# A change to a kernel

A Trainium2 kernel in Tile for eight cores. Each change is traced through the code before it is run; then its result is given, and at the end why.

## The inputs

From the reference program:

~~~python
D_MODEL = 1024
BATCH = 1
SEQ = 256
DEPTH = 2
GRID_W = 64
CTX_LEN = 256
HEAD_DIM = D_MODEL // 16
FNET_GROUPS = 4
FNET_GROUP_DIM = D_MODEL // 8
FNET_WIDTH = FNET_GROUPS * FNET_GROUP_DIM
RET_HEADS = 4
RET_QK_DIM = HEAD_DIM
RET_V_DIM = 2 * HEAD_DIM
RET_CHUNK = 128
EVEN_SPLITS = (FNET_WIDTH,
               FNET_WIDTH + RET_HEADS * RET_QK_DIM,
               FNET_WIDTH + 2 * RET_HEADS * RET_QK_DIM,
               FNET_WIDTH + 2 * RET_HEADS * RET_QK_DIM + RET_HEADS * RET_V_DIM)
EVEN_IN_WIDTH = FNET_WIDTH + 2 * RET_HEADS * RET_QK_DIM + 2 * RET_HEADS * RET_V_DIM
EVEN_OUT_WIDTH = FNET_WIDTH + RET_HEADS * RET_V_DIM
DIFF_HEADS = 8
DIFF_V_DIM = 2 * HEAD_DIM
ODD_IN_WIDTH = 3 * DIFF_HEADS * 2 * HEAD_DIM
ODD_OUT_WIDTH = DIFF_HEADS * DIFF_V_DIM
Q_BLOCK = 128
ROPE_BASE = 10000.0
FFN_DIM = 256 * ((8 * D_MODEL // 3 + 255) // 256)
N_EXPERTS = 8
TOP_K = 2
EXPERT_DIM = 7 * D_MODEL // 2
N_MOD = 6
EPS = 1e-6
~~~

The reference program's inputs, by name, type and shape, before any split over the cores:

~~~text
x: bfloat16 [1, 256, 1024]
c: bfloat16 [1, 1024]
ctx: bfloat16 [1, 256, 1024]
c_ctx: bfloat16 [1024]
w_mod: bfloat16 [2, 1024, 6144]
b_mod: bfloat16 [2, 6144]
w_in_even: bfloat16 [1, 1024, 2048]
w_out_even: bfloat16 [1, 1024, 1024]
ret_decay_fwd: bfloat16 [1, 4]
ret_decay_bwd: bfloat16 [1, 4]
ffn_w1: bfloat16 [1, 1024, 2816]
ffn_w3: bfloat16 [1, 1024, 2816]
ffn_w2: bfloat16 [1, 2816, 1024]
w_in_odd: bfloat16 [1, 1024, 3072]
w_out_odd: bfloat16 [1, 1024, 1024]
q_norm_gain: bfloat16 [1, 64]
k_norm_gain: bfloat16 [1, 64]
lambda_q1: bfloat16 [1, 64]
lambda_k1: bfloat16 [1, 64]
lambda_q2: bfloat16 [1, 64]
lambda_k2: bfloat16 [1, 64]
subln_gain: bfloat16 [1, 128]
w_router: bfloat16 [1, 1024, 8]
moe_w1: bfloat16 [1, 8, 1024, 3584]
moe_w3: bfloat16 [1, 8, 1024, 3584]
moe_w2: bfloat16 [1, 8, 3584, 1024]
~~~

## The kernel

This version passes the check below. Parts that the changes do not touch are left out, as marked.

~~~python
import numpy as np
import ml_dtypes
import concourse.bass as bass
from concourse import mybir
BF = mybir.dt.bfloat16
F32 = mybir.dt.float32
HF = mybir.dt.float16
I32 = mybir.dt.int32
ACT = mybir.ActivationFunctionType
OP = mybir.AluOpType
AX = mybir.AxisListType
G8 = [list(range(8))]
ALL = ("core_a", "core_b", "hbm")
EPS = 1e-6
LAM_INIT = 0.8 - 0.6 * float(np.exp(-0.3 * 1))
def input_shard_spec():
    return {
        "w_mod": (None, None, ALL),
# ... lines 19 to 21 left out
        "ffn_w3": (None, None, ALL),
# ... lines 23 to 60 left out
def kernel(tc, ins, outs):
    nc = tc.nc
    pid = nc.partition_id()
    head = pid // 2
    role = pid % 2
# ... lines 66 to 73 left out
    class Block:
        def __init__(self, outs_, n):
            self.cm = tc.collective(replica_groups=G8, shared_outs=outs_, sems=n)
            self.cc = self.cm.__enter__()
            self.left = list(self.cc.sems)
        def send(self, out, in_, **pat):
            r_ = self.left.pop(0)
            inc = self.cc.remote_dma_broadcast_einops(out, in_, remote_sem=r_, **pat)
            self.cc.wait_inc(r_, inc, acquire=[out])
        def gather(self, out, in_):
            self.send(out, in_, repeat="R p f -> S p R f")
        def shuffle(self, out, in_):
            self.send(out, in_, rearrange="R p S f -> S p R f")
        def end(self):
            self.cm.__exit__(None, None, None)
    def allgather(out, in_):
# ... lines 90 to 92 left out
    V, P = nc.vector, nc.gpsimd
# ... lines 94 to 101 left out
    S, T = InOrder(nc.scalar), InOrder(nc.tensor)
    SILU, LNEXP = "silu_and_others", "natural_log_exp_and_others"
    D_ = nc.sync.dma_start
    def gate(after, loads):
        for out, in_ in loads:
            i = D_(out=out, in_=in_)
            tc.add_manual_dep(i.ins, after.ins.name, mybir.DependencyInfo(mybir.DependencyClass.Sync, mybir.DependencyReason.DATA), reason="load window")
    with tc.sbuf_pool(name="keep", bufs=1) as keep, tc.sbuf_pool(name="moe13", bufs=1) as m13:
        kt = lambda ap: ap.rearrange("(kt p) n -> p kt n", p=128)
# ... lines 111 to 113 left out
        identb = bft[:, 0:128]
        upper = bft[:, 128:256]
        identf = fpt[:]
        rel = bft[:, 1536:2048]
        iota = bft[:, 2048:2304]
        onesb = keep.tile([128, 128], BF, name="onesb")
        V.memset(onesb[:], 1.0)
        identh = keep.tile([128, 128], HF, name="identh")
        epsb = keep.tile([128, 1], F32, name="epsb")
        V.memset(epsb[:], EPS)
        mods = keep.tile([128, 2, 8, 12], F32, name="mods")
        own = keep.tile([128, 2, 6, 2], F32, name="own")
        xT = keep.tile([128, 512], F32, name="xT")
# ... lines 127 to 138 left out
        for e, w, nme in ((0, mw1, "moe_w1"), (0, mw3, "moe_w3"), (1, mw1, "moe_w1")):
            src = kt(ins[nme][0, e])
            for k in range(8):
                resident.append((w[e][:, k:k + 1, :], src[:, k:k + 1, :]))
        def take(n):
            return [resident.pop(0) for _ in range(min(n, len(resident)))]
        def modview(l):
            return mods[:, l].rearrange("p r (t s) -> p (r t) s", s=2).rearrange("p (j d) s -> p j d s", j=6)
# ... lines 147 to 149 left out
        with tc.sbuf_pool(name="early", bufs=1) as E, tc.psum_pool(name="pse", bufs=1) as PS:
            NB = {"tr": 2, "mm": 4, "st": 1}
            def ps(tag, shape=[128, 512], dt=F32):
                return PS.tile(shape, dt, tag=tag, bufs=NB[tag], name=tag)
            we = kt(ins["w_in_even"][0])
            cc16 = E.tile([16, 128], BF, name="cc16")
            bm = E.tile([1, 2, 768], BF, name="bm", tag="bq")
            xn = E.tile([128, 4, 1024], BF, name="xn", tag="A")
            wm0 = E.tile([128, 8, 768], BF, name="wm0", tag="wm")
            wi = E.tile([128, 8, 512], BF, name="wi", tag="wi")
            dec = E.tile([128, 2], BF, name="dec")
            D_(out=xn[:, 0:2, :], in_=ins["ctx"][0].rearrange("(t p) d -> p t d", p=128))
            D_(out=bft[:, 0:128], in_=bft_d[:, 0:128])
            D_(out=xn[:, 2:4, :], in_=ins["x"][0].rearrange("(t p) d -> p t d", p=128))
            D_(out=cc16[0:8, :], in_=ins["c_ctx"].rearrange("(k p) -> k p", p=128))
            D_(out=cc16[8:16, :], in_=ins["c"].rearrange("o (k p) -> (o k) p", p=128))
            wmd = kt(ins["w_mod"][0])
            for i, nme in enumerate(("ret_decay_fwd", "ret_decay_bwd")):
                D_(out=dec[:, i:i + 1], in_=ins[nme][0:1, bass.ds(head, 1)].partition_broadcast(128))
            D_(out=wm0[:, :, 0:384], in_=wmd[:, :, 0:384])
            D_(out=bft[:, 1536:2048], in_=bft_d[:, 1536:2048])
            D_(out=wm0[:, :, 384:768], in_=wmd[:, :, 384:768])
            D_(out=bm[:], in_=ins["b_mod"].rearrange("(o l) n -> o l n", o=1))
            D_(out=ropet[:], in_=role_d[bass.ds(role, 1)].rearrange("o p f -> p (o f)"))
            D_(out=wi[:, :, 192:256], in_=we[:, :, bass.ds(head * 64 + 768, 64)])
            D_(out=wi[:, :, 256:384], in_=we[:, :, bass.ds(head * 128 + 1024, 128)])
            lamv = E.tile([128, 4, 64], BF, name="lamv")
            gains = E.tile([128, 2, 64], BF, name="gains")
            subg = E.tile([128, 1], BF, name="subg")
            rope1 = E.tile([128, 256], F32, name="rope1")
            wo = E.tile([128, 8, 128], BF, name="wo", tag="wo")
            fw1 = E.tile([128, 8, 352], BF, name="fw1", tag="fw1")
            fw3 = E.tile([128, 8, 352], BF, name="fw3", tag="fw3")
            fw2 = E.tile([128, 3, 1024], BF, name="fw2", tag="fw2")
# ... lines 184 to 189 stand in the diff
                        (wi[:, :, 384:512], we[:, :, bass.ds(head * 128 + 1536, 128)]),
                        (bft[:, 128:1536], bft_d[:, 128:1536])] + loads_1()
# ... lines 192 to 198 stand in the diff
            def loads_4():
                r = []
                wod = kt(ins["w_in_odd"][0])
                for q in (1, 2, 0):
                    r.append((wi1[:, :, q * 128:(q + 1) * 128], wod[:, :, bass.ds(pid * 128 + q * 1024, 128)]))
                r.append((wo1[:], kt(ins["w_out_odd"][0])))
                return r
            def loads_5():
                r = [(wr[:], kt(ins["w_router"][0])), (rope1[:], role_d[1, :, 0:256]),
                     (gains[:, 0, :], ins["q_norm_gain"][0:1, :].partition_broadcast(128)),
                     (gains[:, 1, :], ins["k_norm_gain"][0:1, :].partition_broadcast(128)),
                     (subg[:], ins["subln_gain"].rearrange("o d -> d o"))]
                for q, nme in enumerate(("lambda_q1", "lambda_k1", "lambda_q2", "lambda_k2")):
                    r.append((lamv[:, q, :], ins[nme][0:1, :].partition_broadcast(128)))
# ... lines 213 to 216 left out
            def warm(n, then=None):
                for j in range(n):
                    m = T.matmul(scr[:], lhsT=zer[:, 0:128], rhs=zer[:], start=True, stop=True)
                    if j == 1 and then:
                        then(m)
            S.preload_act_table_set(LNEXP)
            O_ = InOrder(V)
            warm(13)
            mhalf = E.tile([128, 2], F32, name="mhalf")
            V.memset(mhalf[:], -0.5)
            csl = E.tile([128, 2, 8], HF, name="csl")
            cf = E.tile([128, 3, 16], F32, name="cf")
            def silu_c():
                cps = ps("tr", [128, 16], BF)
                T.transpose(cps[:], cc16[:], identb[0:16, 0:16])
                O_.tensor_copy(cf[:, 0], cps[:])
                O_.tensor_scalar(out=cf[:, 1], in0=cps[:], scalar1=-1.0, scalar2=80.0, op0=OP.mult, op1=OP.min)
                S.activation(out=cf[:, 1], in_=cf[:, 1], func=ACT.Exp)
                yield
# ... lines 236 to 244 stand in the diff
                    T.matmul(mp[:, 2 * t:2 * t + 2], lhsT=bm[0:1, l, t * 128:(t + 1) * 128], rhs=onesb[0:1, 0:2],
# ... lines 246 to 259 stand in the diff
            junk = E.tile([128, 1024], BF, name="junk", tag="junk")
            junkv = E.tile([128, 1024], BF, name="junkv", tag="u", bufs=2)
            xc = E.tile([128, 4, 128], BF, name="xc")
            hT = E.tile([128, 8, 512], HF, name="hT", tag="C")
            def square(t):
                if t % 2 == 0:
                    S.activation(out=junk[:], in_=xn[:, t, :], func=ACT.Square, accum_out=ss0[:, t:t + 1])
                else:
                    O_.scalar_tensor_tensor(out=junkv[:], in0=xn[:, t, :], scalar=1.0, in1=xn[:, t, :], op0=OP.mult, op1=OP.mult, accum_out=ss0[:, t:t + 1])
            def scale(t):
                O_.tensor_scalar(out=xs[:, t, :], in0=xn[:, t, :], scalar1=r0[:, t:t + 1], scalar2=None, op0=OP.mult)
            tps = {}
            def turn(h):
                for b in range(2):
                    tp = ps("mm")[:].bitcast(HF).rearrange("p (d i) -> p d i", d=4)
                    for dd in range(4):
                        for t in range(2):
                            T.transpose(tp[:, dd, t * 128:(t + 1) * 128], xs[:, 2 * h + t, (b * 4 + dd) * 128:(b * 4 + dd + 1) * 128], identh[:])
                    tps[h, b] = tp
# ... lines 279 to 281 left out
            O_.tensor_copy(identh[:], identb)
# ... lines 283 to 299 left out
            DR = E.tile([128, 2112], F32, name="DR", tag="DR")
            D = DR[:, 0:1024].rearrange("p (t i) -> p t i", t=4)
            relq = DR[:, 1024:2048].rearrange("p (t i) -> p t i", t=2)
            O_.tensor_copy(decf[:], dec[:])
            O_.tensor_scalar(out=nab[:], in0=decf[:], scalar1=-1.0, scalar2=None, op0=OP.mult)
            O_.tensor_tensor(out=nab[:], in0=nab[:], in1=decf[:], op=OP.min)
            S.activation(out=nab[:], in_=nab[:], func=ACT.Exp)
            S.activation(out=nab[:], in_=nab[:], func=ACT.Ln, bias=1.0)
            O_.tensor_copy(xc[:], xn[:, :, bass.ds(pid * 128, 128)])
            O_.scalar_tensor_tensor(out=lg[:], in0=decf[:], scalar=0.0, in1=nab[:], op0=OP.min, op1=OP.subtract)
            O_.tensor_scalar(out=relp[:], in0=rel, scalar1=0.0, scalar2=lg[:, 0:1], op0=OP.max, op1=OP.mult)
            O_.tensor_scalar(out=reln[:], in0=rel, scalar1=0.0, scalar2=lg[:, 1:2], op0=OP.min, op1=OP.mult)
            O_.tensor_scalar(out=relq[:, 0], in0=rel, scalar1=256.0, scalar2=lg[:, 0:1], op0=OP.add, op1=OP.mult)
            O_.tensor_tensor(out=relp[:], in0=relp[:], in1=reln[:], op=OP.subtract)
# ... lines 314 to 330 stand in the diff
                        d = b * 4 + dd
                        sl, src = hT[:, d, s * 256:(s + 1) * 256], tps[s, b][:, dd, :]
                        if b == 0:
                            O_.tensor_scalar(out=sl, in0=src, scalar1=mv0[:, 1, d, s:s + 1], scalar2=mv0[:, 0, d, s:s + 1],
                                             op0=OP.mult, op1=OP.add)
# ... lines 336 to 344 stand in the diff
            v_sb = E.tile([128, 4, 128], BF, name="v_sb", tag="v1")
            for t in range(2):
                pp = ps("mm")
                for k in range(8):
                    T.matmul(pp[:, 0:192], lhsT=hT[:, k, t * 128:(t + 1) * 128], rhs=wi[:, k, 192:384], start=(k == 0), stop=(k == 7))
                S.copy(kc[:, t, :], pp[:, 0:64])
                S.copy(v_sb[:, t, :], pp[:, 64:192])
            for t in range(2):
                pp = ps("mm")
# ... lines 354 to 376 stand in the diff
                    T.matmul(up[:, q * 256:(q + 1) * 256], lhsT=f_sb[:, k, :], rhs=bft[:, 256 + k * 512 + q * 256:256 + k * 512 + (q + 1) * 256],
                             start=(k == 0), stop=(k == 1))
            qkp = ps("tr", [64, 6, 128], BF)
            qkT = E.tile([64, 768], BF, name="qkT", tag="qkT")
            for t in range(2):
# ... lines 382 to 406 stand in the diff
            op_ = ps("mm")
            for a in range(4):
                T.matmul(op_[:, 0:256], lhsT=v_sb[:, a, :], rhs=SD[:, a, :], start=(a == 0), stop=(a == 3))
# ... lines 410 to 468 stand in the diff
            hid = E.tile([128, 2, 3, 256], BF, name="hid")
            rbs, zs = {}, {}
            def ffn_r(s, loads):
                sm, i = sums_of(s, evYf[:, s], f"sm{s}")
# ... lines 473 to 483 stand in the diff
                S.copy(rb[:], rbp[:])
                rbs[s] = rb
            def ffn13(s, a, loads=None):
                o, n = HT[a]
                z = ps("mm")
                for i, w in enumerate((fw1, fw3)):
                    for k in range(8):
                        m = T.matmul(z[0:n, i * 256:(i + 1) * 256], lhsT=w[:, k, o:o + n], rhs=evY[:, s, k, 0:256], start=(k == 0), stop=(k == 7))
                        if loads and i == 0 and k == 0:
                            gate(m, loads)
                zs[s, a] = z
            def ffn_act(s, a):
                o, n = HT[a]
# ... lines 497 to 506 stand in the diff
                    z = ps("mm")
                    for dd in range(2):
                        for a, (o, n) in enumerate(HT):
                            T.matmul(z[:, dd * 256:(dd + 1) * 256], lhsT=fw2[0:n, a, (d + dd) * 128:(d + dd + 1) * 128], rhs=hid[0:n, s, a, :],
# ... lines 511 to 517 stand in the diff
            payZf = E.tile([128, 2, 132], F32, name="payZ", tag="payY")
            payZ = payZf[:].bitcast(HF)
            evZf = E.tile([128, 2, 8, 132], F32, name="evZ", tag="DR")
            evZ = evZf[:].bitcast(HF)
            def x2(s):
                xp = ps("mm")
                for rr in range(8):
# ... lines 525 to 537 stand in the diff
            ffn_act(0, 0)
            ffn_act(0, 1)
            ffn13(0, 2)
            ffn_act(0, 2)
            ffn13(1, 0)
            ffn_r(1, None)
# ... lines 544 to 557 stand in the diff
                c0 = 128 if s == 0 else 0
                b2 = ps("mm")
                for k in range(8):
                    T.matmul(b2[:, c0:384], lhsT=shr[:, k, s:s + 1].to_broadcast([128, 128]), rhs=wi1[:, k, c0:384], start=(k == 0), stop=(k == 7))
# ... lines 562 to 568 stand in the diff
            cc4 = rope1[:, 0:128].rearrange("p (t c) -> p t c", t=2).unsqueeze(2).to_broadcast([128, 2, 2, 64])
            ss4 = rope1[:, 128:256].rearrange("p (t c) -> p t c", t=2).unsqueeze(2).to_broadcast([128, 2, 2, 64])
            O_.tensor_tensor(out=ccg[:], in0=cc4, in1=gain4, op=OP.mult)
            for h in range(2):
                O_.tensor_tensor(out=ssg[:, :, :, h * 32:(h + 1) * 32], in0=ss4[:, :, :, h * 32:(h + 1) * 32],
                                in1=gain4[:, :, :, (1 - h) * 32:(2 - h) * 32], op=OP.mult)
            x2(1)
            blk.end()
            warm(3)
            v1 = E.tile([128, 4, 128], BF, name="v1", tag="v1")
            qkT1 = E.tile([128, 1024], HF, name="qkT1", tag="qkT")
            def rnat(s):
                sm, _ = sums_of(s, evZf[:, s], f"sm{s}")
                r = E.tile([128, 2], F32, tag=f"rn{s}", name="rn")
                rsq(r[:], sm[:], 1024)
                return r
            fa = E.tile([128, 5, 256], F32, name="fa", tag="fw1")
            fbb = E.tile([128, 5, 256], F32, name="fbb", tag="fw3")
# ... lines 587 to 589 left out
            for t in range(2):
                z = ps("mm")
                for k in range(8):
                    T.matmul(z[:, 0:256], lhsT=evZ[:, 0, k, t * 128:(t + 1) * 128], rhs=wi1[:, k, 128:384], start=(k == 0), stop=(k == 7))
                V.scalar_tensor_tensor(out=uc[:, t].rearrange("p m d -> p (m d)"), in0=z[:, 0:128], scalar=rc[:, t:t + 1], in1=bq[:, 0, 128:256], op0=OP.mult, op1=OP.add)
                V.scalar_tensor_tensor(out=v1[:, t, :], in0=z[:, 128:256], scalar=rc[:, t:t + 1], in1=bq[:, 0, 256:384], op0=OP.mult, op1=OP.add)
            warm(3)
            def norm_a(u, usq, uss):
                S.activation(out=usq, in_=u.rearrange("p a m d -> p (a m d)"), func=ACT.Square)
                V.tensor_reduce(out=uss, in_=usq.rearrange("p (a d) -> p a d", a=4), axis=AX.X, op=OP.add)
                rsq(uss, uss, 64)
            def norm_b(u, uss):
                uf = u.rearrange("p a m d -> p (a m) d")
                V.tensor_tensor(out=uf, in0=uf, in1=uss.unsqueeze(2).to_broadcast([128, 4, 64]), op=OP.mult)
            uss = E.tile([128, 3, 4], F32, name="uss")
            unc = E.tile([128, 2, 2, 64], HF, name="unc")
            norm_a(uc, fa[:, 1], uss[:, 2])
            norm_b(uc, uss[:, 2])
            V.tensor_tensor(out=unc[:], in0=uc, in1=gains[:, 1, :].unsqueeze(1).unsqueeze(1).to_broadcast([128, 2, 2, 64]), op=OP.mult)
            rl_ = rnat(1)
            ul, zl = [r4(fa[:, 2 + t]) for t in range(2)], []
            for t in range(2):
                z = ps("mm")
                zl.append(z)
                for k in range(8):
                    m = T.matmul(z[:, 0:384], lhsT=evZ[:, 1, k, t * 128:(t + 1) * 128], rhs=wi1[:, k, :], start=(k == 0), stop=(k == 7))
                    if t == 0 and k == 0:
                        gate(m, take(13))
                V.scalar_tensor_tensor(out=fa[:, 2 + t], in0=z[:, 0:256], scalar=rl_[:, t:t + 1], in1=bq[:, 1, 0:256], op0=OP.mult, op1=OP.add)
                norm_a(ul[t], (fa[:, 4], fbb[:, 4])[t], uss[:, t])
            tq = ps("tr", [128, 2, 128], HF)
            for t in range(2):
                T.transpose(tq[:, t, :], unc[:, t].rearrange("p m d -> p (m d)"), identh[:])
            S.copy(qkT1[:, 256:512], tq[:].rearrange("p a b -> p (a b)"))
            warm(4)
            qkv_ = qkT1[:].rearrange("p (b c) -> p b c", c=512)
            for t in range(2):
                norm_b(ul[t], uss[:, t])
                w1_, w2_ = r4(fbb[:, 2 * t]), r4(fbb[:, 2 * t + 1])
                V.tensor_tensor(out=w1_, in0=ul[t], in1=ccg[:, t].unsqueeze(2).to_broadcast([128, 2, 2, 64]), op=OP.mult)
                for h in range(2):
                    V.tensor_tensor(out=w2_[:, :, :, h * 32:(h + 1) * 32], in0=ul[t][:, :, :, (1 - h) * 32:(2 - h) * 32],
                                    in1=ssg[:, t, :, h * 32:(h + 1) * 32].unsqueeze(2).to_broadcast([128, 2, 2, 32]), op=OP.mult)
                un = E.tile([128, 2, 2, 64], HF, tag="t1", bufs=2, name="un")
                V.tensor_tensor(out=un[:], in0=w1_, in1=w2_, op=OP.add)
                tq = ps("tr", [128, 2, 128], HF)
                for a in range(2):
                    T.transpose(tq[:, a, :], un[:, a].rearrange("p m d -> p (m d)"), identh[:])
                S.copy(qkv_[:, :, t * 128:(t + 1) * 128], tq[:])
                if t == 0:
                    warm(3)
            for t in range(2):
                V.scalar_tensor_tensor(out=v1[:, 2 + t, :], in0=zl[t][:, 256:384], scalar=rl_[:, t:t + 1], in1=bq[:, 1, 256:384], op0=OP.mult, op1=OP.add)
            lp = E.tile([128, 2, 64], F32, name="lp", tag="qk")
            O_.tensor_tensor(out=lp[:], in0=lamv[:, 0:4:2, :], in1=lamv[:, 1:4:2, :], op=OP.mult)
            lsum = E.tile([128, 2], F32, name="lsum")
            O_.tensor_reduce(out=lsum[:], in_=lp[:], axis=AX.X, op=OP.add)
            S.activation(out=lsum[:], in_=lsum[:], func=ACT.Exp)
            O_.scalar_tensor_tensor(out=nlam[:], in0=lsum[:, 1:2], scalar=-LAM_INIT, in1=lsum[:, 0:1], op0=OP.add, op1=OP.subtract)
# ... lines 649 to 654 left out
            for t in range(2):
                for m in range(2):
                    z = ps("mm")
                    T.matmul(z[:], lhsT=qkT1[m * 64:(m + 1) * 64, t * 128:(t + 1) * 128], rhs=qkT1[m * 64:(m + 1) * 64, 256:768], start=True, stop=True)
                    O_.tensor_reduce(out=stt[:, t, m:m + 1], in_=z[:], axis=AX.X, op=OP.max)
# ... lines 660 to 664 left out
            for t in range(2):
                oo = ps("mm", [128, 2, 128], F32)
                oos.append(oo)
                for m in range(2):
                    tp = ps("tr", [128, 4, 128], BF)
                    for a in range(4):
                        T.transpose(tp[:, a, :], Pe[:, t, m, a * 128:(a + 1) * 128], identb)
                    V.tensor_copy(PT[:, t, m], tp[:])
# ... lines 673 to 677 left out
            for t in range(2):
                oo = oos[t]
                o1 = E.tile([128, 128], F32, tag="t2", bufs=2, name="o1")
                V.tensor_scalar(out=o1[:], in0=oo[:, 0, :], scalar1=stt[:, t, 6:7], scalar2=None, op0=OP.mult)
                V.scalar_tensor_tensor(out=o1[:], in0=oo[:, 1, :], scalar=stt[:, t, 7:8], in1=o1[:], op0=OP.mult, op1=OP.add)
                S.activation(out=sq[:, t, 0:128], in_=o1[:], func=ACT.Square, accum_out=stt[:, t, 8:9])
                rsq(stt[:, t, 9:10], stt[:, t, 8:9], 128)
                on = E.tile([128, 128], BF, tag=f"on{t}", name="on")
                V.tensor_scalar(out=on[:], in0=o1[:], scalar1=stt[:, t, 9:10], scalar2=None, op0=OP.mult)
                to = ps("tr", [128, 128], BF)
                T.transpose(to[:], on[:], identb)
                V.tensor_scalar(out=pay5[:, t * 128:(t + 1) * 128], in0=to[:], scalar1=sgf[:], scalar2=None, op0=OP.mult)
            ev5 = E.tile([128, 8, 256], BF, name="ev5", tag="C")
            V.tensor_copy(shm[:].unsqueeze(2), mv1[:, 3, :, 1:2])
# ... lines 692 to 694 left out
            V.tensor_scalar(out=dg5[:], in0=identb, scalar1=own[:, 1, 5, 1:2], scalar2=None, op0=OP.mult)
            allgather(ev5[:], pay5[:])
            warm(4, lambda m: gate(m, take(3)))
            lbp = ps("st", [128, 16], F32)
# ... lines 699 to 701 left out
            warm(2)
            xp = ps("mm")
            for k in range(8):
                T.matmul(xp[:, 0:256], lhsT=wo1[:, k, :], rhs=ev5[:, k, :], start=(k == 0), stop=(k == 7))
            O_.scalar_tensor_tensor(out=x3T[:], in0=xp[:, 0:256], scalar=own[:, 1, 2, 1:2], in1=xT[:, 256:512], op0=OP.mult, op1=OP.add)
            y3 = E.tile([128, 256], F32, name="y3", tag="sgy")
            y3b = E.tile([128, 256], BF, name="y3b", tag="pay1b")
            V.tensor_scalar(out=y3b[:], in0=x3T[:], scalar1=own[:, 1, 4, 1:2], scalar2=None, op0=OP.mult)
            S.activation(out=y3[:], in_=x3T[:], func=ACT.Copy, scale=own[:, 1, 4, 1:2])
            S.activation(out=sq[:, 0], in_=x3T[:], func=ACT.Square)
            wrf = E.tile([128, 8], F32, name="wrf")
            O_.tensor_copy(wrf[:].unsqueeze(1), wr[:, bass.ds(pid, 1), :])
            ty = ps("tr", [128, 256], BF)
            for t in range(2):
                T.transpose(ty[:, t * 128:(t + 1) * 128], y3b[:, t * 128:(t + 1) * 128], identb)
            V.tensor_copy(payX[:, 0:256], ty[:])
            stp = ps("st", [128, 32], F32)
            for t in range(2):
                T.matmul(stp[:, t * 9:t * 9 + 8], lhsT=y3[:, t * 128:(t + 1) * 128], rhs=wrf[:], start=True, stop=True)
                T.matmul(stp[:, t * 9 + 8:t * 9 + 9], lhsT=sq[:, 0, t * 128:(t + 1) * 128], rhs=onesb[:, 0:1], start=True, stop=True)
            O_.tensor_copy(payXf[:, 128:146], stp[:, 0:18])
        with tc.sbuf_pool(name="late", bufs=1, reuse_waits="tile") as L, tc.psum_pool(name="psl", bufs=1) as PL:
            mw2 = [L.tile([128, 14, 1024], BF, name="mw2_0", tag="mw2_0")]
            mw3.append(L.tile([128, 8, 1792], BF, name="mw3_1", tag="mw3_1"))
            src3 = kt(ins["moe_w3"][0, 1])
            def w2_loads(e):
                src = kt(ins["moe_w2"][0, e])
                return [(mw2[e][:, :, c:c + 256], src[:, :, c:c + 256]) for c in range(0, 1024, 256)]
# ... lines 730 to 737 left out
            def stl(dt=F32, shape=[128, 512]):
                return PL.tile(shape, dt, tag="st", bufs=1, name="st")
            mvl = modview(1)
            evXf = L.tile([128, 8, 146], F32, name="evX", tag="evX")
            evX = evXf[:].bitcast(BF)
            allgather(evXf[:], payXf[:])
            zer = keep_zer
            def warm(n):
                for _ in range(n):
                    T.matmul(yt[0][:], lhsT=zer[:, 0:128], rhs=zer[:], start=True, stop=True)
# ... lines 748 to 752 left out
            i = V.tensor_reduce(out=lg2[:], in_=evXf[:, :, 128:146].rearrange("p r f -> p f r"), axis=AX.X, op=OP.add)
            gate(i, resident + w2_loads(0) + [(mw3[1][:, :, c:c + 256], src3[:, :, c:c + 256]) for c in range(0, 1792, 256)])
            lgv = lg2[:].rearrange("p (t c) -> p t c", t=2)
            r3 = L.tile([128, 2], F32, name="r3")
            S.activation(out=r3[:].unsqueeze(2), in_=lgv[:, :, 8:9], func=ACT.Ln, scale=1.0 / 1024, bias=epsb[:])
# ... lines 758 to 765 left out
            for t in range(2):
                V.scalar_tensor_tensor(out=logit[:, t], in0=lgv[:, t, 0:8], scalar=r3[:, t:t + 1], in1=lb[:], op0=OP.mult, op1=OP.add)
            for t in range(2):
                V.max(out=m8[:, t], in_=logit[:, t])
            for t in range(2):
                V.tensor_scalar(out=selb[:, t], in0=logit[:, t, bass.ds(head * 2, 2)], scalar1=m8[:, t, 1:2], scalar2=None, op0=OP.is_ge)
# ... lines 772 to 782 left out
            T.matmul(posp[:, 2:4], lhsT=onesb[:], rhs=selb[:, 0], start=False, stop=True)
            T.matmul(posp[:, 4:6], lhsT=onesb[:], rhs=selb[:, 0], start=True, stop=False)
            T.matmul(posp[:, 4:6], lhsT=onesb[:], rhs=selb[:, 1], start=False, stop=True)
# ... lines 786 to 790 left out
            O_.scalar_tensor_tensor(out=cnti[:], in0=cntf[:, 1:2], scalar=512.0, in1=cntf[:, 0:1], op0=OP.mult, op1=OP.add)
# ... lines 792 to 804 left out
            warm(4)
# ... lines 806 to 822 left out
            def gather_e(e):
                for d in range(0, 8, 2):
# ... lines 825 to 829 left out
                    for dd in range(2):
                        h_, z_, b_ = he[d // 2 % 2][:, e, d // 4 * 2 + dd, :], z[:, dd * 256:(dd + 1) * 256], shm[:, d + dd:d + dd + 1]
                        if d // 2 % 2 == 0:
                            O_.tensor_scalar(out=h_.shape_from_register(rv_[e]), in0=z_.shape_from_register(rv_[e]), scalar1=b_, scalar2=None, op0=OP.add)
# ... lines 834 to 837 left out
            V.tensor_scalar(out=sm2[:, 4:6], in0=sm2[:, 2:4], scalar1=1.0, scalar2=None, op0=OP.add)
            V.reciprocal(sm2[:, 6:8], sm2[:, 4:6])
            V.tensor_tensor(out=gato[:], in0=gat[:, :, bass.ds(head * 2, 2)], in1=sm2[:, 6:8].unsqueeze(2).to_broadcast([128, 2, 2]), op=OP.mult)
# ... lines 841 to 843 left out
            def gate_t(e):
                gp2 = stl(BF, [128, 2, 256])
                for st in range(2):
                    for t in range(2):
                        T.transpose(gp2[:, st, t * 128:(t + 1) * 128], Pg[:, e, t, st * 128:(st + 1) * 128], identb)
# ... lines 849 to 855 left out
            def move(j, dst, src):
                if j % 2:
                    S.copy(dst, src)
                else:
                    O_.tensor_copy(dst, src)
# ... lines 861 to 869 left out
            def turn_pair(e, j):
                y = yt[2 + j % 2]
                for dd in range(2):
                    for st in range(2):
                        o_, i_ = y[:, st * 256 + dd * 128:st * 256 + (dd + 1) * 128], identb
                        if st:
                            o_, i_ = o_.shape_from_register(rt_[4 + e]), i_.shape_from_register(rt_[4 + e])
                        T.matmul(o_, lhsT=yT[e, j][:, dd * 256 + st * 128:dd * 256 + (st + 1) * 128], rhs=i_, start=True, stop=True)
                move(j + 1, Y[:, e, :, j * 256:(j + 1) * 256], y[:].rearrange("p (s c) -> p s c", s=2))
            def combine_pair(j):
                z = znext()
                for dd in range(2):
                    d = 2 * j + dd
                    for i, (st, e) in enumerate(((0, 0), (1, 0), (1, 1), (0, 1))):
                        zz, gg = z[:, dd * 256:(dd + 1) * 256], G[:, e, st, :]
                        if st:
                            zz, gg = zz.shape_from_register(rt_[2 + e]), gg.shape_from_register(rt_[2 + e])
                        T.matmul(zz, lhsT=Y[:, e, st, d * 128:(d + 1) * 128], rhs=gg, start=(i == 0), stop=(i == 3))
                move(j, mo[:, :, 2 * j:2 * j + 2, :].rearrange("p t a b -> p a t b"), z[:].rearrange("p (a t b) -> p a t b", a=2, t=2))
            for e in range(2):
                for o in range(14):
# ... lines 891 to 895 left out
                    sl = sl2[o % 3]
                    S.activation(out=sl[:].shape_from_register(ra_[e]), in_=z[:, 0:256].shape_from_register(ra_[e]), func=ACT.Silu)
                    O_.tensor_tensor(out=hm[:, e, o, :], in0=z[:, 256:512], in1=sl[:], op=OP.mult)
# ... lines 899 to 902 left out
                if e == 0:
# ... lines 904 to 907 left out
                    for t in range(2):
                        T.transpose(xt_[:, t * 128:(t + 1) * 128], x3T[:, t * 128:(t + 1) * 128], identf)
# ... lines 910 to 926 left out
            blk = Block([mr[:, 0], mr[:, 1], evo[:, 0], evo[:, 1]], 4)
            for t in range(2):
                blk.shuffle(mr[:, t], mo[:, t])
            for t in range(2):
# ... lines 931 to 933 left out
                V.tensor_tensor(out=po[:, t], in0=xo[:, 0:128], in1=x3n[:, t * 128:(t + 1) * 128], op=OP.add)
                blk.gather(evo[:, t], po[:, t])
            blk.end()
            for t in range(2):
                nc.sync.dma_start(out=outs[0][0, t * 128:(t + 1) * 128, :].rearrange("p (r f) -> p r f", r=8), in_=evo[:, t])
~~~

## The check

Each version is built for the chip and then run in the instruction-level simulator with its race detector on. The run must end, and the outputs must be finite and agree with the reference within bounds. A version can fail by a data race, a semaphore race, a deadlock, NaN or inf, wrong values, a read of memory that it has not written, or a refusal by the build. The simulator fills memory that was never written with NaN and refuses most reads of bytes that still belong to an earlier tile. Tile gives a tile its slot at its first write; tiles of one tag take their slots in the order in which the code first writes them, while other ready work may be reordered; a deadlock over slots is found when the kernel is built.

## Change 1, to the kernel above

~~~diff
--- before.py
+++ after.py
@@ -184,6 +184,7 @@
             wm1 = E.tile([128, 8, 768], BF, name="wm1", tag="wm")
             wi1 = E.tile([128, 8, 384], BF, name="wi1", tag="wi")
             wo1 = E.tile([128, 8, 128], BF, name="wo1", tag="wo")
+            wm1d = kt(ins["w_mod"][1])
             def loads_0():
                 return [(wi[:, :, 128:192], we[:, :, bass.ds(head * 64 + 512, 64)]),
                         (wi[:, :, 0:128], we[:, :, bass.ds(head * 128, 128)]),
@@ -192,7 +193,8 @@
             def loads_1():
                 return [(wo[:], kt(ins["w_out_even"][0])),
                         (fw1[:], kt(ins["ffn_w1"][0])),
-                        (fw3[:], kt(ins["ffn_w3"][0]))]
+                        (fw3[:], kt(ins["ffn_w3"][0])),
+                        (wm1[:, :, 0:384], wm1d[:, :, 0:384])]
             def loads_2():
                 return [(fw2[:, 0:2, :], kt(ins["ffn_w2"][0, 0:256])),
                         (fw2[0:96, 2, :], ins["ffn_w2"][0, 256:352]), (bft[:, 2048:2304], bft_d[:, 2048:2304])] + loads_5()
@@ -236,9 +238,11 @@
                 O_.tensor_scalar(out=cf[:, 1], in0=cf[:, 1], scalar1=1.0, scalar2=None, op0=OP.add)
                 O_.reciprocal(cf[:, 2], cf[:, 1])
                 O_.tensor_tensor(out=csl[:].rearrange("p s k -> p (s k)"), in0=cf[:, 0], in1=cf[:, 2], op=OP.mult)
-            def mod_layer(l, wm, loads=None, gather=None):
+            def mod_send(l, wm, gather, between=0):
                 mp = ps("st")
                 for t in range(6):
+                    if t == 3:
+                        warm(between)
                     for k in range(8):
                         T.matmul(mp[:, 2 * t:2 * t + 2], lhsT=wm[:, k, t * 128:(t + 1) * 128], rhs=csl[:, :, k],
                                  start=(k == 0), stop=False)
@@ -246,14 +250,15 @@
                              start=False, stop=True)
                 mine = E.tile([128, 12], F32, name=f"mmine{l}")
                 i = O_.tensor_copy(mine[:], mp[:, 0:12])
-                (gather or allgather)(mods[:, l], mine[:])
-                if loads is not None:
-                    gate(i, loads)
+                gather(mods[:, l], mine[:])
+                return i
+            def mod_done(l):
                 mv = modview(l)
                 for j in (1, 4):
-                    V.tensor_scalar(out=mv[:, j], in0=mv[:, j], scalar1=1.0, scalar2=None, op0=OP.add)
-                V.tensor_copy(own[:, l].unsqueeze(2), mv[:, :, bass.ds(pid, 1), :])
+                    O_.tensor_scalar(out=mv[:, j], in0=mv[:, j], scalar1=1.0, scalar2=None, op0=OP.add)
                 return mv
+            def mod_own(l):
+                O_.tensor_copy(own[:, l].unsqueeze(2), modview(l)[:, :, bass.ds(pid, 1), :])
             ss0 = E.tile([128, 4], F32, name="ss0")
             r0 = E.tile([128, 4], F32, name="r0")
             xs = E.tile([128, 4, 1024], HF, name="xs", tag="B")
@@ -314,17 +319,18 @@
             S.activation(out=relq[:, 0], in_=relq[:, 0], func=ACT.Exp, bias=ropet[:, 257:258])
             O_.tensor_scalar(out=reln[:], in0=rel, scalar1=-256.0, scalar2=lg[:, 1:2], op0=OP.add, op1=OP.mult)
             S.activation(out=D[:, 2:4].rearrange("p t i -> p (t i)"), in_=relp[:], func=ACT.Exp, bias=ropet[:, 256:257])
-            mv0 = mod_layer(0, wm0, loads_0())
+            gate(mod_send(0, wm0, allgather, 2), loads_0())
             S.activation(out=relq[:, 1], in_=reln[:], func=ACT.Exp, scale=-1.0, bias=ropet[:, 257:258])
             ev1 = E.tile([128, 2, 8, 256], BF, name="ev1", tag="A")
             ev1a, ev1b = ev1[:, 0], ev1[:, 1]
             evYf = E.tile([128, 2, 8, 132], F32, name="evY", tag="B")
             evY = evYf[:].bitcast(HF)
-            blk = Block([ev1a, ev1b, evYf[:, 0], evYf[:, 1]], 4)
+            blk = Block([ev1a, ev1b, evYf[:, 0], evYf[:, 1], mods[:, 1]], 5)
             tp = ps("tr", [128, 512], BF)
             for t in range(4):
                 T.transpose(tp[:, t * 128:(t + 1) * 128], xc[:, t, :], identb)
-            warm(5)
+            warm(8)
+            mv0 = mod_done(0)
             for s in range(2):
                 for dd in range(4):
                     for b in range(2):
@@ -336,9 +342,7 @@
                         else:
                             S.activation(out=sl, in_=src, func=ACT.Identity, scale=mv0[:, 1, d, s:s + 1],
                                          bias=mv0[:, 0, d, s:s + 1])
-            V.tensor_copy(xT[:], tp[:])
-            V.tensor_copy(identf, identb)
-            V.tensor_tensor(out=D[:, 0:2].rearrange("p t i -> p (t i)"), in0=relq[:, 0], in1=relq[:, 1], op=OP.add)
+            O_.tensor_tensor(out=D[:, 0:2].rearrange("p t i -> p (t i)"), in0=relq[:, 0], in1=relq[:, 1], op=OP.add)
             f_sb = E.tile([128, 2, 128], BF, name="f_sb")
             qk = E.tile([128, 2, 2, 64], BF, name="qk", tag="qk")
             kc = E.tile([128, 2, 64], BF, name="kc")
@@ -354,23 +358,21 @@
                 for k in range(8):
                     T.matmul(pp[:, 0:384], lhsT=hT[:, k, bass.ds(role * 256 + t * 128, 128)], rhs=wi[:, k, 0:384],
                              start=(k == 0), stop=(k == 7))
-                S.copy(f_sb[:, t, :], pp[:, 0:128])
-                S.copy(v_sb[:, 2 + t, :], pp[:, 256:384])
                 src = pp[:, 128:256].rearrange("p (a c) -> p a c", a=2)
                 t1 = E.tile([128, 2, 64], F32, name="t1", tag="t1", bufs=2)
                 t2 = E.tile([128, 2, 64], F32, name="t2", tag="t2", bufs=2)
                 cct = ropet[:, t * 64:(t + 1) * 64].unsqueeze(1).to_broadcast([128, 2, 64])
-                V.tensor_tensor(out=t1[:], in0=src, in1=cct, op=OP.mult)
+                O_.tensor_tensor(out=t1[:], in0=src, in1=cct, op=OP.mult)
                 for hlf in range(2):
                     sst = ropet[:, 128 + t * 64 + hlf * 32:128 + t * 64 + (hlf + 1) * 32].unsqueeze(1).to_broadcast([128, 2, 32])
-                    V.tensor_tensor(out=t2[:, :, hlf * 32:(hlf + 1) * 32], in0=src[:, :, (1 - hlf) * 32:(2 - hlf) * 32], in1=sst, op=OP.mult)
-                V.tensor_tensor(out=qk[:, t], in0=t1[:], in1=t2[:], op=OP.add)
+                    O_.tensor_tensor(out=t2[:, :, hlf * 32:(hlf + 1) * 32], in0=src[:, :, (1 - hlf) * 32:(2 - hlf) * 32], in1=sst, op=OP.mult)
+                O_.tensor_tensor(out=qk[:, t], in0=t1[:], in1=t2[:], op=OP.add)
+                S.copy(f_sb[:, t, :], pp[:, 0:128])
+                S.copy(v_sb[:, 2 + t, :], pp[:, 256:384])
             gp = ps("mm")
             for k in range(8):
                 T.matmul(gp[:, 0:256], lhsT=wi[:, k, 384:512], rhs=hT[:, k, bass.ds(role * 256, 256)], start=(k == 0), stop=(k == 7))
             sg = E.tile([128, 256], F32, name="sg", tag="sgy")
-            sge = E.tile([128, 256], F32, name="sge", tag="rb1")
-            V.tensor_scalar(out=sge[:], in0=gp[:, 0:256], scalar1=-1.0, scalar2=80.0, op0=OP.mult, op1=OP.min)
             up = ps("mm")
             for q in range(2):
                 for k in range(2):
@@ -382,25 +384,27 @@
                 T.transpose(qkp[:, t, :], qk[:, t, 0, :], identb)
                 T.transpose(qkp[:, 2 + t, :], kc[:, t, :], identb)
                 T.transpose(qkp[:, 4 + t, :], qk[:, t, 1, :], identb)
-            V.tensor_copy(qkT[:], qkp[:].rearrange("p a b -> p (a b)"))
+            O_.tensor_copy(qkT[:], qkp[:].rearrange("p a b -> p (a b)"))
+            sge = E.tile([128, 256], F32, name="sge", tag="rb1")
+            O_.tensor_scalar(out=sge[:], in0=gp[:, 0:256], scalar1=-1.0, scalar2=80.0, op0=OP.mult, op1=OP.min)
             usb = E.tile([128, 512], BF, name="usb")
             S.copy(usb[:], up[:])
             S.activation(out=sge[:], in_=sge[:], func=ACT.Exp)
             S.activation(out=sge[:], in_=sge[:], func=ACT.Ln, bias=1.0)
             S.activation(out=sge[:], in_=sge[:], func=ACT.Exp, scale=-1.0)
-            V.tensor_tensor(out=sg[:], in0=gp[:, 0:256], in1=sge[:], op=OP.mult)
             SD = E.tile([128, 4, 256], BF, name="SD", tag="SD")
             for hh in range(2):
                 sp = ps("mm")
                 for a in range(2):
                     T.matmul(sp[:, a * 256:(a + 1) * 256], lhsT=qkT[:, 256 + (2 * hh + a) * 128:256 + (2 * hh + a + 1) * 128],
                              rhs=qkT[:, 0:256], start=True, stop=True)
-                V.tensor_tensor(out=SD[:, 2 * hh:2 * hh + 2].rearrange("p a b -> p (a b)"), in0=sp[:],
+                O_.tensor_tensor(out=SD[:, 2 * hh:2 * hh + 2].rearrange("p a b -> p (a b)"), in0=sp[:],
                                 in1=D[:, 2 * hh:2 * hh + 2].rearrange("p a b -> p (a b)"), op=OP.mult)
             yp = ps("mm")
             for q in range(2):
                 T.matmul(yp[:, 0:256], lhsT=bft[:, 1280 + q * 128:1280 + (q + 1) * 128], rhs=usb[:, q * 256:(q + 1) * 256],
                          start=(q == 0), stop=(q == 1))
+            O_.tensor_tensor(out=sg[:], in0=gp[:, 0:256], in1=sge[:], op=OP.mult)
             pay1a = E.tile([128, 256], BF, name="pay1a", tag="pay1a")
             S.copy(pay1a[:], yp[:, 0:256])
             blk.gather(ev1a, pay1a[:])
@@ -410,59 +414,66 @@
             sqo = E.tile([128, 256], BF, name="sqo")
             S.activation(out=sqo[:], in_=op_[:, 0:256], func=ACT.Square)
             og = E.tile([128, 256], F32, name="og", tag="rb0")
-            V.tensor_tensor(out=og[:], in0=op_[:, 0:256], in1=sg[:], op=OP.mult)
+            O_.tensor_tensor(out=og[:], in0=op_[:, 0:256], in1=sg[:], op=OP.mult)
             sqp = ps("mm")
             T.matmul(sqp[:, 0:256], lhsT=onesb[:], rhs=sqo[:], start=True, stop=True)
             rso = E.tile([128, 256], F32, name="rso", tag="rb1")
             rsq(rso[:], sqp[:, 0:256], 128)
             pay1b = E.tile([128, 256], BF, name="pay1b", tag="pay1b")
-            V.tensor_tensor(out=pay1b[:], in0=og[:], in1=rso[:], op=OP.mult)
+            O_.tensor_tensor(out=pay1b[:], in0=og[:], in1=rso[:], op=OP.mult)
             S.preload_act_table_set(SILU)
             blk.gather(ev1b, pay1b[:])
-            warm(4)
-            payYf = E.tile([128, 2, 132], F32, name="payY", tag="payY")
-            payY = payYf[:].bitcast(HF)
-            sq = E.tile([128, 2, 256], BF, name="sq")
-            def finish_x(l, j, s, xsl, sums, y_bf):
-                V.tensor_scalar(out=y_bf, in0=xsl, scalar1=own[:, l, j, s:s + 1], scalar2=None, op0=OP.mult)
-                S.activation(out=sq[:, s], in_=xsl, func=ACT.Square)
-                stp = ps("st", [128, 16], F32)
-                for t in range(2):
-                    T.matmul(stp[:, t:t + 1], lhsT=sq[:, s, t * 128:(t + 1) * 128], rhs=onesb[:, 0:1], start=True, stop=True)
-                V.tensor_copy(sums, stp[:, 0:2])
-            xps = [ps("mm"), ps("mm")]
-            for s in range(2):
-                V.memset(payYf[:, s, 130:132], 0.0)
-                for m in range(4):
-                    i = T.matmul(xps[s][:, 0:256], lhsT=wo[:, m, :], rhs=ev1a[:, 2 * m + s, :], start=(m == 0), stop=False)
-                    if s == 0 and m == 0:
-                        gate(i, loads_2())
-            for s in range(2):
-                for m in range(4):
-                    T.matmul(xps[s][:, 0:256], lhsT=wo[:, 4 + m, :], rhs=ev1b[:, 2 * m + s, :], start=False, stop=(m == 3))
-            for s in range(2):
-                xsl = xT[:, s * 256:(s + 1) * 256]
-                O_.scalar_tensor_tensor(out=xsl, in0=xps[s][:, 0:256], scalar=own[:, 0, 2, s:s + 1], in1=xsl, op0=OP.mult, op1=OP.add)
-                finish_x(0, 4, s, xsl, payYf[:, s, 128:130], payY[:, s, 0:256])
-                blk.gather(evYf[:, s], payYf[:, s])
-            blk.end()
+            mod_own(0)
+            O_.tensor_copy(xT[:], tp[:])
+            O_.tensor_copy(identf, identb)
             HT = ((0, 128), (128, 128), (256, 96))
             shb = E.tile([128, 8, 2], BF, name="shb")
-            V.tensor_copy(shb[:], mv0[:, 3])
+            O_.tensor_copy(shb[:], mv0[:, 3])
             bp = ps("st", [128, 16], F32)
             for i, w in enumerate((fw1, fw3)):
                 for a, (o, n) in enumerate(HT):
                     c0 = (i * 3 + a) * 2
                     for k in range(8):
                         T.matmul(bp[0:n, c0:c0 + 2], lhsT=w[:, k, o:o + n], rhs=shb[:, k, :], start=(k == 0), stop=(k == 7))
-            warm(5)
             fb = E.tile([128, 2, 3, 2], F32, name="fb")
             for i in range(2):
-                V.tensor_copy(fb[:, i, 0:2, :], bp[:, i * 6:i * 6 + 4].rearrange("p (a s) -> p a s", a=2))
-                V.tensor_copy(fb[0:96, i, 2, :], bp[0:96, i * 6 + 4:i * 6 + 6])
+                O_.tensor_copy(fb[:, i, 0:2, :], bp[:, i * 6:i * 6 + 4].rearrange("p (a s) -> p a s", a=2))
+                O_.tensor_copy(fb[0:96, i, 2, :], bp[0:96, i * 6 + 4:i * 6 + 6])
+            payYf = E.tile([128, 2, 132], F32, name="payY", tag="payY")
+            payY = payYf[:].bitcast(HF)
+            sq = E.tile([128, 2, 256], BF, name="sq")
+            def finish_x(l, j, s, xp, pay):
+                xsl = xT[:, s * 256:(s + 1) * 256]
+                jg = 2 if j == 4 else 5
+                O_.scalar_tensor_tensor(out=xsl, in0=xp, scalar=own[:, 0, jg, s:s + 1], in1=xsl, op0=OP.mult, op1=OP.add)
+                S.activation(out=sq[:, s], in_=xsl, func=ACT.Square)
+                O_.tensor_scalar(out=pay[:].bitcast(HF)[:, s, 0:256], in0=xsl, scalar1=own[:, l, j, s:s + 1], scalar2=None, op0=OP.mult)
+                stp = ps("st", [128, 16], F32)
+                for t in range(2):
+                    T.matmul(stp[:, t:t + 1], lhsT=sq[:, s, t * 128:(t + 1) * 128], rhs=onesb[:, 0:1], start=True, stop=True)
+                return stp
+            def send_x(s, stp, pay, ev):
+                O_.tensor_copy(pay[:, s, 128:130], stp[:, 0:2])
+                blk.gather(ev[:, s], pay[:, s])
+            xps = [ps("mm"), ps("mm")]
+            for s in range(2):
+                O_.memset(payYf[:, s, 130:132], 0.0)
+                for m in range(4):
+                    i = T.matmul(xps[s][:, 0:256], lhsT=wo[:, m, :], rhs=ev1a[:, 2 * m + s, :], start=(m == 0), stop=False)
+                    if s == 0 and m == 0:
+                        gate(i, [(wm1[:, :, 384:768], wm1d[:, :, 384:768])])
+            for s in range(2):
+                for m in range(4):
+                    T.matmul(xps[s][:, 0:256], lhsT=wo[:, 4 + m, :], rhs=ev1b[:, 2 * m + s, :], start=False, stop=(m == 3))
+            s0 = finish_x(0, 4, 0, xps[0][:, 0:256], payYf)
+            send_x(0, s0, payYf, evYf)
+            s1 = finish_x(0, 4, 1, xps[1][:, 0:256], payYf)
+            send_x(1, s1, payYf, evYf)
+            mod_send(1, wm1, blk.gather)
+            blk.end()
             def sums_of(s, evy, tag):
                 sm = E.tile([128, 2], F32, tag=tag, name="sm")
-                i = V.tensor_reduce(out=sm[:], in_=evy[:, :, 128:130].rearrange("p r f -> p f r"), axis=AX.X, op=OP.add)
+                i = O_.tensor_reduce(out=sm[:], in_=evy[:, :, 128:130].rearrange("p r f -> p f r"), axis=AX.X, op=OP.add)
                 return sm, i
             fo = E.tile([128, 2, 8, 256], BF, name="fo", tag="A")
             fr = E.tile([128, 2, 8, 256], BF, name="fr", tag="C")
@@ -473,11 +484,11 @@
                 if loads:
                     gate(i, loads)
                 r = E.tile([128, 2], F32, tag=f"rn{s}", name="rn")
-                V.tensor_scalar(out=sm[:], in0=sm[:], scalar1=1.0 / 1024, scalar2=EPS, op0=OP.mult, op1=OP.add)
+                O_.tensor_scalar(out=sm[:], in0=sm[:], scalar1=1.0 / 1024, scalar2=EPS, op0=OP.mult, op1=OP.add)
                 P.tensor_tensor(out=r[:], in0=sm[:], in1=mhalf[:], op=OP.pow)
                 dg = E.tile([128, 2, 128], BF, tag=f"dg{s}", name="dg")
                 for t in range(2):
-                    V.tensor_scalar(out=dg[:, t, :], in0=identb, scalar1=r[:, t:t + 1], scalar2=None, op0=OP.mult)
+                    O_.tensor_scalar(out=dg[:, t, :], in0=identb, scalar1=r[:, t:t + 1], scalar2=None, op0=OP.mult)
                 rbp = ps("tr", [128, 256], F32)
                 T.matmul(rbp[:], lhsT=onesb[:], rhs=dg[:].rearrange("p a b -> p (a b)"), start=True, stop=True)
                 rb = E.tile([128, 256], F32, tag=f"rb{s}", name="rb")
@@ -497,10 +508,10 @@
                 z, rb = zs[s, a], rbs[s]
                 u = E.tile([128, 2, 256], F32, tag="u", bufs=2, name="u")
                 for i in range(2):
-                    V.tensor_tensor(out=u[0:n, i], in0=z[0:n, i * 256:(i + 1) * 256], in1=rb[0:n, :], op=OP.mult)
+                    O_.tensor_tensor(out=u[0:n, i], in0=z[0:n, i * 256:(i + 1) * 256], in1=rb[0:n, :], op=OP.mult)
                 sl = E.tile([128, 256], F32, tag="sl", bufs=2, name="sl")
                 S.activation(out=sl[0:n, :], in_=u[0:n, 0], func=ACT.Silu, bias=fb[0:n, 0, a, s:s + 1])
-                V.scalar_tensor_tensor(out=hid[0:n, s, a, :], in0=u[0:n, 1], scalar=fb[0:n, 1, a, s:s + 1], in1=sl[0:n, :],
+                O_.scalar_tensor_tensor(out=hid[0:n, s, a, :], in0=u[0:n, 1], scalar=fb[0:n, 1, a, s:s + 1], in1=sl[0:n, :],
                                        op0=OP.add, op1=OP.mult)
             def ffn2(s):
                 for d in range(0, 8, 2):
@@ -511,7 +522,7 @@
                                      start=(a == 0), stop=(a == 2))
                     dst = fo[:, s, d:d + 2, :].rearrange("p a b -> p (a b)")
                     if d % 4 == 0:
-                        V.tensor_copy(dst, z[:])
+                        O_.tensor_copy(dst, z[:])
                     else:
                         S.copy(dst, z[:])
                 blk.shuffle(fr[:, s], fo[:, s])
@@ -525,13 +536,10 @@
                     m = T.matmul(xp[:, 0:256], lhsT=identb, rhs=fr[:, s, rr, :], start=(rr == 0), stop=(rr == 7))
                     if s == 1 and rr == 0:
                         gate(m, take(1))
-                xsl = xT[:, s * 256:(s + 1) * 256]
-                O_.scalar_tensor_tensor(out=xsl, in0=xp[:, 0:256], scalar=own[:, 0, 5, s:s + 1], in1=xsl, op0=OP.mult, op1=OP.add)
-                V.memset(payZf[:, s, 130:132], 0.0)
-                finish_x(1, 1, s, xsl, payZf[:, s, 128:130], payZ[:, s, 0:256])
-                blk.gather(evZf[:, s], payZf[:, s])
-            loads_3 = [(wm1[:], kt(ins["w_mod"][1]))] + loads_4()
-            blk = Block([fr[:, 0], mods[:, 1], evZf[:, 0], fr[:, 1], evZf[:, 1]], 5)
+                O_.memset(payZf[:, s, 130:132], 0.0)
+                send_x(s, finish_x(1, 1, s, xp[:, 0:256], payZf), payZf, evZf)
+            loads_3 = loads_2() + loads_4()
+            blk = Block([fr[:, 0], evZf[:, 0], fr[:, 1], evZf[:, 1]], 4)
             ffn13(0, 0, loads_3)
             ffn_r(0, None)
             ffn13(0, 1)
@@ -544,14 +552,15 @@
             ffn2(0)
             ffn_act(1, 0)
             ffn13(1, 1)
-            mv1 = mod_layer(1, wm1, take(3), blk.gather)
             ffn_act(1, 1)
-            ffn13(1, 2)
+            ffn13(1, 2, take(2))
+            x2(0)
             ffn_act(1, 2)
-            x2(0)
             ffn2(1)
             S.preload_act_table_set(LNEXP)
             shr = E.tile([128, 8, 2], HF, name="shr")
+            mv1 = mod_done(1)
+            mod_own(1)
             O_.tensor_copy(shr[:], mv1[:, 0])
             bq = E.tile([128, 2, 384], F32, name="bq", tag="bq")
             for s in range(2):
@@ -562,7 +571,7 @@
                 if s == 0:
                     S.copy(bq[:, s, c0:384], b2[:, c0:384])
                 else:
-                    V.tensor_copy(bq[:, s, c0:384], b2[:, c0:384])
+                    O_.tensor_copy(bq[:, s, c0:384], b2[:, c0:384])
             ccg = E.tile([128, 2, 2, 64], F32, name="ccg")
             ssg = E.tile([128, 2, 2, 64], F32, name="ssg")
             gain4 = gains[:].unsqueeze(1).to_broadcast([128, 2, 2, 64])
~~~

### Trace

1. The diff, hunk by hunk.
   - `wm1d`; `loads_1` gains columns 0:384 of `wm1` (tag "wm").
   - `mod_layer` splits into `mod_send` (PSUM "st", matmuls, send), `mod_done` (add 1 to rows j=1 and j=4) and `mod_own` (fills `own[:, l]`).
   - The layer-0 call becomes `gate(mod_send(0, ...), loads_0())`. Block 1 goes from 4 to 5 semaphores with `mods[:, 1]`. `warm(8)`, `mod_done(0)`.
   - The copies of `tp` into `xT` and `identf` move below the send of `pay1b`. `D[:, 0:2]` goes to `O_`.
   - Rope work goes to `O_`; the `f_sb` and `v_sb` copies come later.
   - `sge` is made after `qkT`; `sg` is made after `yp`.
   - `shb`, `bp` and `fb` move ahead of the `xps` matmuls. `finish_x` is rewritten, `send_x` is new, and `mod_send(1, wm1, blk.gather)` precedes `blk.end()`.
   - `sums_of`, `ffn_r`, `ffn_act` and `ffn2` go to `O_`.
   - `x2` uses the new helpers. `loads_3 = loads_2() + loads_4()`. Block 2 has 4 semaphores.
   - `x2(0)` moves ahead of `ffn_act(1, 2)`; `mod_done(1)` and `mod_own(1)` stand after `ffn2(1)`.

2. Does `wm1` land in `wm0`'s slot too early? Both carry tag "wm" with one buffer. The first write of `wm1` is now in `loads_0()`, gated on `i`, the copy of `mp` into `mine`. That copy follows all 6 x 8 matmuls that read `wm0`. The second half, `wm1[:, :, 384:768]`, is gated on the first `xps` matmul, and `mod_send(1)` reads it through the tile afterwards. Columns 0:384 plus 384:768 make 768, which `t` = 0..5 covers. This closes on the `gate` lines.

3. `mod_send(0)`: for t=0, eight matmuls write `mp[:, 0:2]`, and the bias matmul ends the group with `stop=True`. At t=3 `warm(2)` writes `scr`, while the t=2 group is already stopped and t=3 has not started. t=5 writes columns 10:12. No accumulation is cut. `scr` is allocated in lines not shown.

4. Semaphore count of Block 1. Outputs: `ev1a, ev1b, evY 0, evY 1, mods[:, 1]`, n = 5. Sends in order: `blk.gather(ev1a)`, `blk.gather(ev1b)`, two in `send_x`, one in `mod_send(1)`. `left.pop(0)` is called five times, matching the output order. Block 2: `fr 0` from `ffn2(0)`, `evZ 0` from `x2(0)`, `fr 1` from `ffn2(1)`, `evZ 1` from `x2(1)`: four, in order. While Block 1 is open, `mod_done(0)` writes `mods[:, 0]`, elements 0..95 of a partition; `mods[:, 1]` is 96..191, so they do not meet.

5. PSUM tag "tr", two slots. `tp` now stays live until `O_.tensor_copy(xT[:], tp[:])`, after `pay1b`. Between them the only other "tr" tile is `qkp`, which takes the second slot. The next one is `rbp` in `ffn_r`, written after both have been read. Can the copy depend on something that waits for `tp`'s slot? Its predecessors on `O_` reach `pay1b` through `sqp` and `op_`, all of tag "mm". No cycle follows.

6. PSUM tag "mm", four slots. `gp` is held until `sg`, now after `yp` in the text. Live: `gp`, `up`, `sp` hh=0, `sp` hh=1, then `yp` needs a fifth. `up` is released by `S.copy(usb[:], up[:])`, which `yp` needs in any case. Even if `yp` had to take `gp`'s slot, `sg` needs only `sge` (earlier on ScalarE) and earlier `O_` work, the `SD` products, none of which need `yp`. The wait can be met. `rso` reuses tag "rb1" from `sge`; `sg`, the last reader of `sge`, stands before the `og` product and `rso`.

7. PSUM tag "st", one slot: `mp`(0), `bp`, `stp` s=0, `stp` s=1, `mp`(1). Each is emptied by a copy to SBUF before the next is needed: `mine`, `fb`, `send_x`, `send_x`, `mine`. In `bp`, `T` reads `fw1` and `fw3`, whose loads are gated only on layer 0's `mine`, so nothing later on `T` feeds them. Operands moved to `O_` remain VectorE reads with a single PSUM tensor input (`og`: `op_` and `sg`; `finish_x`: `xp` and `xT`), which is within the Trainium skill's PSUM limit of one PSUM tensor input to a VectorE instruction.

8. Who writes `own` before each read? The tile is `own = keep.tile([128, 2, 6, 2], F32, name="own")`, and in the printed code only `mod_own` fills it. For layer 0: `mod_own(0)` stands after the send of `pay1b`; the first readers are `finish_x(0, 4, 0, ...)` with `own[:, 0, 2, 0:1]` and `own[:, 0, 4, 0:1]`. Both are rows of l=0, already written, with the +1 on j=4 from `mod_done(0)`. Layer 0 holds.

9. For layer 1, `x2(s)` runs `send_x(s, finish_x(1, 1, s, xp[:, 0:256], payZf), payZf, evZf)`. Inside, with l=1, j=1: `jg = 2 if j == 4 else 5`, so the residual reads `own[:, 0, 5, s:s + 1]`, written. The next VectorE line is `O_.tensor_scalar(out=pay[:].bitcast(HF)[:, s, 0:256], in0=xsl, scalar1=own[:, l, j, s:s + 1], ...)`, which for s=0 reads `own[:, 1, 1, 0:1]`.

10. Is `own[:, 1]` filled by then? The new order is `ffn_act(1, 1)`, `ffn13(1, 2, take(2))`, `x2(0)`, `ffn_act(1, 2)`, `ffn2(1)`, the table preload, `shr`, `mv1 = mod_done(1)`, `mod_own(1)`. The removed line `mv1 = mod_layer(1, wm1, take(3), blk.gather)` stood before `x2(0)` and used to run `V.tensor_copy(own[:, l].unsqueeze(2), ...)` for l=1. The early `mod_send(1)` fills only `mine` and `mods[:, 1]`, not `own`.

11. Could the scheduler move the `mod_own(1)` write ahead of the read? The dependencies come from traced access order: the read in `x2(0)` is traced first, so the later write waits for it. Both also go through `O_`, the in-order wrapper on VectorE. `own` sits in pool "keep", which opens first and outlives the others, so its l=1 half (elements 12..23 of a partition) has no writer before this point in any printed line. The read meets unwritten bytes, 128 partitions of NaN fill; its product goes into `payZ[:, 0, 0:256]`, which is sent to all cores through `evZf[:, 0]`.

12. Remaining places. `x2(1)` comes after `mod_own(1)` and reads a filled row. `take(1)` at s=1, `take(2)` in `ffn13(1, 2)` and the later `take(13)` only apportion the resident loads. `loads_2()` now starts with `loads_3` in `ffn13(0, 0, loads_3)`; `fw2` is first read in `ffn2(0)` and `lamv` and `gains` later still, so the loads come before the readers.

13. Weighing. Slots, semaphore counts and `wm1` windows close. The one fault is certain on every schedule: `x2(0)` uses `own[:, 1, 1, 0:1]` before `mod_own(1)` writes it. The forecast is a read of never-written memory.

Verdict before the run: it reads memory that it has not written, or goes out of bounds (chance of passing: 3 in 100).

### Result

The version read memory that it had not written, or went out of bounds.

~~~text
concourse.bass_interp.WorkerFailure: Worker process crashed during simulation: 1 (exit code 1), 2 (exit code 1), 3 (exit code 1), 4 (exit code 1), 5 (exit code 1), 6 (exit code 1), 7 (exit code 1), 8 (exit code 1)
Worker 1 raised RuntimeError: Attempt to read data for sbuf tensor own_116 (id: 13) accessed memory that's uninitialized
(The other workers' errors are in this exception's `raised`, and on stderr.)
~~~

## Trying a fix

Steps 9 to 11 found it. The uninitialized tensor `own_116` (id: 13) in worker 1's message is `own`; all 8 workers crashed. A repair must put `mod_done(1)` and `mod_own(1)` before `x2(0)`, after the early `mod_send(1, wm1, blk.gather)`.

~~~diff
--- before.py
+++ after.py
@@ -555,4 +555,6 @@
             ffn_act(1, 1)
             ffn13(1, 2, take(2))
+            mv1 = mod_done(1)
+            mod_own(1)
             x2(0)
             ffn_act(1, 2)
@@ -560,6 +562,4 @@
             S.preload_act_table_set(LNEXP)
             shr = E.tile([128, 8, 2], HF, name="shr")
-            mv1 = mod_done(1)
-            mod_own(1)
             O_.tensor_copy(shr[:], mv1[:, 0])
             bq = E.tile([128, 2, 384], F32, name="bq", tag="bq")
~~~

`own[:, 1]` is now filled before `x2(0)` reads it, and `mv1` exists before `shr`. The two calls still run once each, so rows j=1 and j=4 gain 1 once. They add no tile or semaphore. They wait on `mods[:, 1]`, sent before Block 1 ends from work that needs nothing of Block 2, so no cycle appears. The remaining risk is a fault that the crash hid, perhaps in PSUM slots or load windows. Chance of passing: 88 in 100.

The patched version passed the check.

The run confirms that writing `own[:, 1]` ahead of `x2(0)` is enough, and so that the crash hid no second fault; the patched version was not run on a chip. The patch cures the fault and keeps the early send. In it the `O_` work of `x2(0)`, `ffn_act(1, 2)` and `ffn2(1)` stands behind the wait for `mods[:, 1]`; the matmuls into `xp` in `x2(0)` do not need it. The printed lines show no other place to mend.

## Why change 1 failed

The check decides the case: memory must be written before a VectorE instruction reads it. Before the change, `mod_layer(1, ...)` sent the modulation, added the 1 and filled the layer-1 half of `own` in one call ahead of `x2(0)`, so the order of the three could not come apart.

By the code a chip would be harmed too (not run): whatever bytes `own` held would scale the payload that is gathered into `evZ` and used on every core.

The trace in hindsight. Step 10 decided it; steps 9 and 11 fixed the read and the absence of an earlier writer in the printed code. Step 1 errs in "The copies of `tp` into `xT` and `identf`": only `xT` is copied from `tp`, while the other line is `O_.tensor_copy(identf, identb)`. This does not touch the fault. Step 3 rests on left-out lines for where `scr` lives. The failing version was built and reached the simulator, so its slots did not deadlock, but its run stopped at `own` and settles nothing about the later lines. The patched version, which shares all but the moved lines, meets the check with them.

To carry over. When one helper is split into a send, a completion and an own-slice step, list every buffer the old helper filled and check that each is still written before its first reader, including readers inside functions called between the pieces.
